# A change to a kernel

A Trainium2 kernel in raw Bass. Each change is traced through the code before it is run; then its result is given, and at the end why.

## The inputs

From the reference program:

~~~python
D_MODEL = 1024
BATCH = 1
SEQ = 512
DEPTH = 2
HEAD_DIM = 64
N_A_LAYERS = DEPTH // 2
N_B_LAYERS = DEPTH - N_A_LAYERS
MAIN_W = (3 * D_MODEL) // 4
DIFF_HEADS = MAIN_W // (2 * HEAD_DIM)
DIFF_W = DIFF_HEADS * 2 * HEAD_DIM
SB_HEADS = MAIN_W // HEAD_DIM
SB_W = SB_HEADS * HEAD_DIM
MEM_HEADS = 4
MEM_LEN = 256
MEM_W = D_MODEL - MAIN_W
MEM_HEAD_DIM = MEM_W // MEM_HEADS
MIX_W = DIFF_W + MEM_W
A_IN = 3 * DIFF_W + MEM_W + MIX_W
B_IN = SB_W + MEM_W + MIX_W
ROPE_DIM = HEAD_DIM // 4
ROPE_THETA = 500000.0
BLOCK = 128
EPS = 1e-6
CHUNK = 64
GM_WIDTH = 1024
GM_GROUPS = 4
GM_BLOCK = 128
MLA_HEADS = 8
MLA_NOPE = 128
MLA_ROPE = 64
MLA_VDIM = 128
MLA_QK_DIM = MLA_NOPE + MLA_ROPE
MLA_Q_RANK = 384
MLA_KV_RANK = 256
MLA_WIDTH = MLA_HEADS * MLA_VDIM
ROPE_THETA_2 = 10000.0
Q_BLOCK = 128
LRU_WIDTH = 1280
LRU_BLOCKS = 16
LRU_BW = LRU_WIDTH // LRU_BLOCKS
LRU_C = 8.0
CONV_W = 4
N_IN = sum(IN_SIZES)
_drawn_inputs = setup_inputs
def setup_inputs(seed=0):
    out = dict(first_inputs(seed))
    for name, value in second_inputs(seed + 1).items():
        if name != "x":
            out[name + "_2"] = value
    return out
def setup_inputs(seed=0):
    import zlib
    import numpy as np
    out = dict(_drawn_inputs(seed))
    spreads = {}
    factors = {'a_q_norm': 4.754,
     'a_k_norm': 4.111,
     'a_lambda_q1': 3.3,
     'a_lambda_k2': 8.0,
     'a_subln': 3.773,
     'kv_norm': 5.679,
     'b_norm': 5.498,
     'mem_norm': 8.0,
     'mem_q_norm': 8.0,
     'mem_k_norm': 8.0,
     'gm_ln_g_2': 40.288,
     'gm_ln_b_2': 42.424,
     'gm_bs_2': 36.8,
     'mla_q_norm_g_2': 23.371,
     'mla_kv_norm_g_2': 22.996,
     'lru_b_a_2': 64.0,
     'lru_b_x_2': 64.0,
     'post_norm_g_2': 23.032,
     'lru_conv_w_2': 4.9,
     'lru_conv_b_2': 8.0,
     'lru_w_a_2': 8.0,
     'lru_w_x_2': 8.0,
     'lru_lambda_2': 8.0,
     'w_proj_c_2': 4.444}
    for name, (base, spread) in spreads.items():
        noise = np.random.default_rng([zlib.crc32(name.encode()), seed]).standard_normal(out[name].shape)
        drawn = base * np.exp(spread * noise) if base else spread * noise
        out[name] = __import__('jax').numpy.asarray(drawn.astype(out[name].dtype))
    for name, factor in factors.items():
        out[name] = (out[name] * factor).astype(out[name].dtype)
    return out
~~~

## The kernel

This version passes the check below. Parts that the changes do not touch are left out, as marked.

~~~python
import math
import numpy as np
import concourse.bass as bass
from concourse import mybir
FP32 = mybir.dt.float32
FP32R = mybir.dt.float32r
INT32 = mybir.dt.int32
BF16 = mybir.dt.bfloat16
ACT = mybir.ActivationFunctionType
ALU = mybir.AluOpType
AX_X = mybir.AxisListType.X
P = 128
SEQ, DM = 512, 1024
KT = DM // P
TB = SEQ // P
HD = 64
# ... lines 17 to 21 left out
MH = 4
LAYERS = 2
LH = 8
QR, KVR = 3, 2
LW = 1280
LT = LW // P
LB = 80
# ... lines 29 to 39 stand in the diff
    out = []
    for l in range(2):
        out += names(f"mem{l}.k", 2) + names(f"mem{l}.v", 2)
    for s in ("a", "b"):
        if s == "a":
            out += names("a.q", MT) + names("a.k", MT) + names("a.v", 6)
        else:
# ... lines 47 to 49 left out
def branch_out(s, blocks):
    out, at = [], 0
    for d in range(KT):
        out.append(f"{s}.merge{d}")
        while at * 8 < blocks * (d + 1):
            out.append(f"{s}.proj{at}")
            at += 1
    return out
def layer_stream():
    out = names("cq", QR) + names("ckv", KVR) + ["kr"] + names("zb", LH) + names("uv", 2) + names("up", 7)
    out += branch_out("b", 8)
    out += names("gv", 8)
# ... lines 62 to 68 stand in the diff
SLOTS = NF + LAYERS * NL
def columns(parts):
    at, out = 0, {}
    for name, n in parts:
        out[name] = at
        at += n
    return out, at
FIRST_COLS, N_FIRST = columns([("a_norm", 8), ("kv_norm", 8), ("b_norm", 8), ("mem_norm", 16), ("a_q", 1),
                               ("a_k", 1), ("subln", 1), ("mem_q", 2), ("mem_k", 2), ("lam", 4)])
LAYER_COLS, N_LAYER = columns([("pre", 8), ("cq", QR), ("ckv", KVR), ("post", 8), ("conv", 4 * LT),
                               ("conv_b", LT), ("b_a", LT), ("b_x", LT), ("lam", LT)])
# ... lines 80 to 83 left out
class Signals:
# ... lines 85 to 88 left out
    def sem(self, kind):
        if kind not in self.sems:
            self.sems[kind] = self.nc.alloc_semaphore(f"{self.section}_{kind}")
            self.counts[kind] = 0
        return self.sems[kind]
    def mark(self, kind, *keys):
        sem = self.sem(kind)
        self.counts[kind] += 1
        for key in keys:
            self.plan[key, self.section] = (kind, self.counts[kind])
        return sem, 1
    def after(self, *key):
        if not self.rehearsed:
            return self.sem("rehearsal"), 1
        kind, count = self.rehearsed[key, self.section]
        return self.sem(kind), count
class Part:
    COUNTED = frozenset("job read sq sq_used sums sums_used std ln_var half_var_used std_used raw raw_used nrm nrm_used "
                        "turned turned_used gate gate_used score score_used max exp beta rest_of prob ptp pt unit mix "
# ... lines 108 to 112 left out
    def mark(self, kind, *keys):
        return self.signals.mark(kind, *[self.named(k) for k in keys])
    def after(self, *key):
        return self.signals.after(*self.named(key))
def build(nc, stream, x_in, mem_in, pos_in, const_in, tables_in, first_in, layer_in, rows_in, ws_in, out, plans):
    base = -(-nc.sbuf_base // 64) * 64
    cursor = [0]
    def place(name, at, shape, dt=FP32):
        size = int(np.prod(shape[1:]))
        assert base + 4 * (at + size) <= nc.sbuf_usable_end, name
        return nc.alloc_sbuf_tensor_at(name, shape, dt, offset=base + 4 * at)
    def sb(name, shape, dt=FP32):
        at = cursor[0]
        cursor[0] += -(-int(np.prod(shape[1:])) // 8) * 8
        return place(name, at, shape, dt)
# ... lines 128 to 135 left out
    lcols = sb("lcol", [P, LAYERS, N_LAYER])
    at_sq = cursor[0]
    sq = sb("sq", [P, 2, SEQ])
# ... lines 139 to 141 left out
    tmp = sb("tmp", [P, SEQ])
# ... lines 143 to 145 left out
    lam8 = sb("lam8", [P, 2, LT])
# ... lines 147 to 152 left out
    y = sb("y", [P, LT, 2, SEQ], FP32R)
    at_0 = cursor[0]
    at_1 = at_y + 2 * MT * SEQ + TB * MAIN
    km, vm = place("km", at_1, [P, 2, 2, MEM]), place("vm", at_1 + 1024, [P, 2, 2, MEM])
    qm, yf1 = place("qm", at_1 + 2048, [P, 2, SEQ]), place("yf1", at_1 + 3072, [P, KT, SEQ])
    memraw = place("memraw", at_1 + 7168, [P, KT, MEM])
    PT = 1664
    prob1, pt1 = place("prob1", at_raw, [P, 8, SEQ]), place("pt1", at_1 + 7168, [P, 2 * PT + 2 * P])
    pt3 = place("pt3", at_sq, [P, PT])
    q1, k1 = place("q1", at_y, [P, MT, SEQ]), place("k1", at_y + 3072, [P, MT, SEQ])
    v1 = place("v1", at_y + 6144, [P, TB, MAIN])
    yf2, kept = place("yf2", at_0, [P, KT, SEQ]), place("kept", at_0 + 4096, [P, SEQ])
    qr = place("qr", at_0 + 4608, [P, 4, SEQ])
    craw, prob2 = place("craw", at_0 + 6656, [P, QR + KVR, SEQ]), place("prob2", at_0 + 6656, [P, 4, SEQ])
    qn, kn = place("qn", at_h, [P, LH, SEQ]), place("kn", at_h + 4096, [P, LH, SEQ])
    pt2 = place("pt2", at_y, [P, 3 * PT])
    kr, v2 = place("kr", at_y + 5120, [P, SEQ]), place("v2", at_y + 5632, [P, TB, DM])
    merged = place("merged", at_0, [P, KT, SEQ])
    gv = place("gv", at_0 + 4608, [P, TB, DM])
    ws, bs = place("ws", at_0 + 8704, [P, 4, P]), place("bs", at_0 + 9216, [P, 4 * P])
# ... lines 173 to 178 stand in the diff
        return nc.alloc_psum_tensor(name, [P, SEQ], FP32)
    proj = [bank("proj0"), bank("proj1")]
    stat, turned = bank("stat"), bank("turned")
    score = [bank("score0"), bank("score1")]
    ptp, mix = bank("ptp"), bank("mix")
    apart = (score + proj, [ptp, turned])
    beside = (score + [turned, proj[1]], [ptp, ptp])
# ... lines 186 to 191 left out
    def lc(l, name, i=0):
        return lcols[:, l, LAYER_COLS[name] + i:LAYER_COLS[name] + i + 1]
# ... lines 194 to 199 left out
    layers_done = nc.alloc_semaphore("layers_done")
    cols_loaded = nc.alloc_semaphore("cols_loaded")
    rows_loaded = nc.alloc_semaphore("rows_loaded")
    stored = nc.alloc_semaphore("stored")
    signals = Signals(nc, "run", plans)
    first = Part(signals, "first")
    layers = [Part(signals, l) for l in range(LAYERS)]
# ... lines 207 to 212 stand in the diff
    def steps_of(kind):
        return [(t, e, i) for t, hs in enumerate(tiles_of(kind)) for i in range(TB) for e in range(len(hs))]
    def unit_of(kind, t, e):
        return t * len(tiles_of(kind)[0]) + e
    def lead(kind):
        return 3
    def run(kind, ahead, now, after):
        steps = steps_of(kind)
        for z in range(-max(d for _, d in ahead), len(steps) + max(d for _, d in after)):
# ... lines 222 to 240 left out
    def pt_cols(kind, u, kb, a, b):
        at = (SEQ if kind == "mem" else SEQ - P) * kb
        return pt_home(kind, u)[:, at + a:at + b]
    def pt_blocks(kind, u, i, nk):
        wide = SEQ if kind == "mem" else SEQ - P
        if nk == 1:
            return pt_home(kind, u)[:, i * P:i * P + P].unsqueeze(1)
        return pt_home(kind, u)[:, 0:nk * wide].rearrange("p (k q) -> p k q", k=nk)[:, :, i * P:i * P + P] \
            if i * P + P <= wide else pt_last(kind, u, nk, wide)
    def pt_last(kind, u, nk, wide):
        at = SEQ - wide
        return pt_home(kind, u)[:, at:at + nk * wide].rearrange("p (k q) -> p k q", k=nk)[:, :, wide - P:wide]
    def mix_of(kind, e):
        return stat if kind == "mla" and e else mix
# ... lines 255 to 262 left out
    class Counts:
        def __init__(self):
            self.n = dict.fromkeys(("job", "sq", "norm", "turn", "head", "step", "map", "unit", "tile", "gate"), 0)
        def next(self, what):
            self.n[what] += 1
            return self.n[what] - 1
    def sp_program(sp):
# ... lines 270 to 274 left out
        sp.dma_start(tmp[:, :].bitcast(INT32), pos_in[0:1, :].partition_broadcast(P)).then_inc(consts_loaded, 16)
# ... lines 276 to 284 left out
    def pool_program(pool):
        for p in range(SLOTS):
            pool.wait_ge(split_upper, p + 1)
            for a in range(0, SLOT, SLOT // 4):
                b = a + SLOT // 4
                ins = nc.gpsimd.tensor_tensor(lower[:, p % RING, a:b], raw_ring[:, p % RAWS, a:b],
                                              upper[:, p % RING, a:b].bitcast(FP32), ALU.subtract)
            ins.then_inc(split_lower, 1)
    def pe_program(pe):
        class Stream:
# ... lines 295 to 298 left out
            def slot(self, name):
                r = self.at[name] % RING
                return lambda a, b: (upper[:, r, a:b], lower[:, r, a:b])
            def need(self, name):
                p = self.at[name]
                if p not in self.seen:
                    assert p - self.gone < RING, name
                    self.seen.add(p)
                    pe.wait_ge(split_lower, p + 1)
            def finish(self, name):
                self.finish_at(self.at[name] + 1)
            def finish_at(self, p):
                self.done = p
        last_at = {}
        def hold(S, j, b):
            at = j % 2 if b < 2 else b
            if at in last_at:
                pe.wait_ge(*S.after("read", last_at[at]))
            last_at[at] = j
        def mm(o, lhsT, rhs, start, stop):
            return nc.tensor.matmul(o, lhsT, rhs, start=start, stop=stop)
        def products(o, lhsT, rhs, start, stop):
            first_ = nc.tensor.matmul(o, lhsT[0], rhs[0], start=start, stop=False)
            nc.tensor.matmul(o, lhsT[0], rhs[1], start=False, stop=False)
            return first_, nc.tensor.matmul(o, lhsT[1], rhs[0], start=False, stop=stop)
        def both(src, tile, a, b):
            return src[:, tile, 0, a:b], src[:, tile, 1, a:b]
        def release(W, ins):
            if W.done > W.gone:
                ins.then_inc(slots_used, W.done - W.gone)
                W.gone = W.done
        def job_units(S, C, W, pairs, cols=SEQ, at=None):
            j = C.next("job")
            at = j % 2 if at is None else at
            if at in last_at:
                pe.wait_ge(*S.after("read", last_at[at]))
            last_at[at] = j
            for n, (name, lhsT, rhs, key) in enumerate(pairs):
# ... lines 337 to 339 left out
                begun, ins = products(proj[at][:, 0:cols], lhsT, rhs, n == 0, n == len(pairs) - 1)
# ... lines 341 to 345 left out
            ins.then_inc(*S.mark("projected", ("job", j)))
        def job(S, C, W, pairs, cols=SEQ):
            for _ in job_units(S, C, W, pairs, cols):
                pass
# ... lines 350 to 355 left out
        def full(S, C, W, name, src, key, cols=SEQ, release_=True):
# ... lines 357 to 361 left out
        def tokens(S, C, W, slots, src, key, width, blocks, first_tile=0, reads=False):
            j0 = C.n["job"]
            per = SLOT // width
            for n, name in enumerate(slots):
                s = W.slot(name)
                W.need(name)
                for b in range(blocks):
# ... lines 369 to 371 left out
                    for k in range(per):
# ... lines 373 to 375 left out
                        begun, ins = products(o, both(src, tile, b * P, b * P + P), s(k * width, k * width + width),
# ... lines 377 to 379 left out
                    if n == len(slots) - 1:
                        ins.then_inc(*S.mark("projected", ("job", C.next("job"))))
                        plans["released", j0 + b] = W.gone
                    elif reads and b == blocks - 1:
                        ins.then_inc(*S.mark("tiles_read", ("tiles_read", n)))
                W.finish(name)
        def group(S, C, W, slots, src, key):
            j0 = C.n["job"]
            for k in range(KT):
                for b, name in enumerate(slots):
# ... lines 390 to 395 left out
                    begun, ins = products(token_bank(j0 + b, b)[:, :], s(k * P, k * P + P), both(src, k, 0, SEQ),
# ... lines 397 to 399 left out
                    if k == KT - 1:
                        ins.then_inc(*S.mark("projected", ("job", C.next("job"))))
                        plans["released", j0 + b] = W.gone
                        W.finish(name)
        def squares(S, C, weights, n, cols=SEQ, between=None):
# ... lines 405 to 409 left out
            for i in range(n):
# ... lines 411 to 413 left out
                pe.wait_ge(*S.after("sq", t))
                ins = mm(stat[:, 0:cols], weights, sq[:, t % 2, 0:cols], i == 0, i == n - 1)
                ins.then_inc(*S.mark("summed", ("sq_used", t), ("sums", m)))
        def turn(S, C, swap, n):
# ... lines 418 to 421 left out
            mm(turned[:, :], swap, nrm[:, n % 2, :], True, True).then_inc(*S.mark("turned", ("turned", m)))
        def heads(S, C, W, jobs, rotate, cols=SEQ, together=None):
# ... lines 424 to 448 left out
        def attention(S, C, kind, score_ops, value, after=(), gates=None):
# ... lines 450 to 452 left out
            for j in (1, 2):
                pe.wait_ge(*S.after("read", C.n["job"] - j))
            if C.n["turn"]:
                pe.wait_ge(*S.after("turned_used", C.n["turn"] - 1))
            def scores(z, t, e, i):
                if e:
                    return
                n, opened = keys(kind, i), []
# ... lines 461 to 466 left out
                for y_ in range(len(opened[0][1])):
                    for b, ops, mask in opened:
                        ins = mm(scores4[b % 4][:, 0:n], *ops[y_], y_ == 0, y_ == len(ops) - 1 and mask is None)
                        if mask is None:
                            ins.then_inc(*S.mark("scored", ("score", b)))
# ... lines 472 to 475 left out
            def now(z, t, e, i):
# ... lines 477 to 482 left out
                for kb in range(keys(kind, i) // P):
                    ins = nc.tensor.transpose(ptps[s % 2][:, kb * P:kb * P + P], src[:, kb * P:kb * P + P],
                                              c("ident"))
                ins.then_inc(*S.mark("transposed", ("ptp", s)))
# ... lines 487 to 493 left out
            late = []
            def mixing():
# ... lines 496 to 502 left out
                for kb in range(nk):
                    q0 = 0 if kind == "mem" else kb * P
                    for e in heads_:
                        u = u0 + unit_of(kind, t, e)
                        o = mix_of(kind, e)[0 if kind == "mla" else HD * e:P if width == P else HD * e + HD, q0:SEQ]
                        ins = mm(o, value(t, e, kb), pt_cols(kind, u, kb, q0, SEQ), kb == 0, kb == nk - 1)
                ins.then_inc(*S.mark("mixed", *[("unit", u0 + unit_of(kind, t, e)) for e in heads_], ("mix", tile)))
# ... lines 510 to 517 left out
        S, C = first, Counts()
        W = Stream()
# ... lines 520 to 572 left out
        for l in range(LAYERS):
# ... lines 574 to 587 left out
            def up(n0, n, first_in_):
                pairs = []
# ... lines 590 to 607 left out
            W.finish("up6")
# ... lines 609 to 611 left out
            def mla_ops(t, e, i, m, n):
                hd, lo = 2 * t + e, HD * e
                return [(qn[:, hd, i * P:i * P + P], kn[:, hd, 0:n]),
                        (qr[lo:lo + HD, t, i * P:i * P + P], kr[lo:lo + HD, 0:n])], mask_of("chunk")
            pe.wait_ge(*S.after("sums_used", C.n["norm"] - 1))
            attention(S, C, "mla", mla_ops, lambda t, e, kb: v2[:, kb, (2 * t + e) * P:(2 * t + e) * P + P])
            pe.wait_ge(*S.after("mix_used", C.n["tile"] - 1))
            def out_and_merge(s, blocks):
                for d in range(KT):
                    full(S, C, W, f"{s}.merge{d}", h, (lambda k: ("h2", k)) if s == "b" and d == 0 else None, release_=False)
                    pairs = []
                    for k in range(blocks):
                        n = blocks * d + k
                        w = W.slot(f"{s}.proj{n // 8}")
                        pairs.append((f"{s}.proj{n // 8}", w(n % 8 * P, n % 8 * P + P), both(y, k, 0, SEQ),
                                      ("y", s, k) if d == 0 else None))
                    job(S, C, W, pairs)
                    after = [f"{s}.proj{blocks * (d + 1) // 8}", f"{s}.merge{d + 1}"] if d < KT - 1 else []
                    W.finish_at(min([W.at[n] for n in after] or [W.at[f"{s}.proj{blocks - 1}"] + 1]))
# ... lines 631 to 633 left out
            def mixed_tokens(d):
# ... lines 635 to 638 left out
                for half in range(2):
                    row = bs_halves[0:1, half, d // 2 * P:d // 2 * P + P]
                    mm(score[d % 2][:, :].rearrange("p (n q) -> p n q", n=TB), one_row[0:1, :],
                       row.unsqueeze(1).broadcast_to((1, TB, P)), half == 0, False)
                for n in range(TB):
                    if d == 0:
                        pe.wait_ge(*S.after("gv", n))
                    ins = mm(score[d % 2][:, n * P:n * P + P], gv[:, n, d * P:d * P + P], ws[:, d // 2, :], False, n == TB - 1)
                ins.then_inc(*S.mark("scored", ("mixed_tokens", d)))
            for d in range(KT):
                full(S, C, W, f"u{d}", h, None)
                full(S, C, W, f"za{d}", h, None)
                if d:
                    mixed_tokens(d - 1)
            mixed_tokens(KT - 1)
# ... lines 654 to 676 stand in the diff
                squares(S, C, c("ones"), KT)
    def act_program(act):
        loaded = [None]
        def tables(name="natural_log_exp_and_others"):
            if loaded[0] != name:
                nc.scalar.preload_act_table_set(name)
                loaded[0] = name
# ... lines 684 to 691 left out
        def next_job(S, C):
            j = C.next("job")
            feed(plans["released", j] + RING)
            return j
        def squares(S, C, srcs, scale, cols=SEQ, jobs=False):
            if jobs:
                next_job(S, C)
            for i, (src, key) in enumerate(srcs):
                if jobs and i + 1 < len(srcs):
                    next_job(S, C)
                t = C.next("sq")
# ... lines 703 to 706 left out
                nc.scalar.activation(sq[:, t % 2, 0:cols], src, ACT.Square).then_inc(*S.mark("squared", ("sq", t)))
            root(S, C, scale, cols)
        def root(S, C, scale, cols=SEQ):
            m = C.next("norm")
            act.wait_ge(*S.after("sums", m))
            if m >= 2:
                act.wait_ge(*S.after("std_used", m - 2))
            tables()
            nc.scalar.activation(std[:, m % 2, 0:cols], stat[:, 0:cols], ACT.Ln, bias=small[:, 0:1], scale=scale)\
# ... lines 716 to 718 left out
            nc.scalar.activation(half_var[:, 0:cols], stat[:, 0:cols], ACT.Identity, bias=small[:, 1:2], scale=-0.5 * scale)\
# ... lines 720 to 723 left out
        def heads(S, C, n, cols=SEQ, together=False):
            for i in range(n + 1):
                if i < n:
                    j, k, t = next_job(S, C), C.next("head"), C.next("sq")
                    bank_ = token_bank(j, i if together and i < 4 else 0)
# ... lines 729 to 731 left out
                    nc.scalar.activation(raw[:, k % 2, 0:cols], bank_[:, 0:cols], ACT.Copy)\
# ... lines 733 to 735 left out
                    nc.scalar.activation(sq[:, t % 2, 0:cols], bank_[:, 0:cols], ACT.Square)\
                        .then_inc(*S.mark("squared", ("sq", t), ("read", j)))
                if i:
                    root(S, C, 1.0 / HD, cols)
        def take(S, C, dst, func=ACT.Copy, cols=SEQ, keys_=(), waits=(), block=0, bank_=None, used=True, **more):
            j = next_job(S, C)
            if func != ACT.Copy:
                loaded[0] = None
            act.wait_ge(*S.after("job", j))
            for key in waits:
                act.wait_ge(*S.after(*key))
            src = token_bank(j, block) if bank_ is None else bank_
            nc.scalar.activation(dst, src[:, 0:cols], func, **more)\
                .then_inc(*S.mark("taken", *([("read", j)] if used else []), *keys_))
        def take_gate(S, C, func, block=0):
            g = C.next("gate")
            take(S, C, gate[:, g % 2, :], func, keys_=[("gate", g)], block=block,
                 waits=[("gate_used", g - 2)] if g >= 2 else [])
        def attention(S, C, kind, after=((lambda t: None, 1),), gates=None):
# ... lines 755 to 759 left out
            def free(s):
                if s >= 4:
                    act.wait_ge(*S.after("ptp", s - 4))
# ... lines 763 to 770 left out
            def exps(z, t, e, i):
# ... lines 772 to 774 left out
                for m in range(maps(kind)):
                    b = b0 + z * maps(kind) + m
                    act.wait_ge(*S.after("max", b))
                    nc.scalar.activation(prob(s, m)[:, 0:n], scores4[b % 4][:, 0:n], ACT.Exp,
                                         bias=small[:, 16 + b % 4:17 + b % 4], scale=scale,
                                         accum_out=small[:, 20 + b % 4:21 + b % 4])\
                        .then_inc(*S.mark("exps", ("exp", b), ("score_used", b)))
            def now(z, t, e, i):
                s, u = C.next("step"), u0 + unit_of(kind, t, e)
                act.wait_ge(*S.after("ptp", s))
# ... lines 785 to 797 left out
            if kind in ("stick", "mem"):
                act.wait_ge(*S.after("std_used", C.n["norm"] - 1))
# ... lines 800 to 802 left out
        S, C = first, Counts()
# ... lines 804 to 809 left out
        nc.scalar.activation(small[:, 10:12], ptp[:, 0:2], ACT.Exp).then_inc(*S.mark("lam_exps", ("lam_exps",)))
# ... lines 811 to 817 left out
        for l, s in enumerate("ab"):
# ... lines 819 to 831 left out
            def mix_square(t):
                k = C.next("sq")
                act.wait_ge(*S.after("mix", t))
                if k >= 2:
                    act.wait_ge(*S.after("sq_used", k - 2))
                nc.scalar.activation(sq[:, k % 2, :], mix[:, :], ACT.Square)\
                    .then_inc(*S.mark("squared", ("sq", k)))
# ... lines 839 to 854 left out
        for l in range(LAYERS):
            S, loaded[0] = layers[l], None
            for n in range(QR + KVR):
                j, t = next_job(S, C), C.next("sq")
                bank_ = token_bank(j, n if n < 4 else 0)
                act.wait_ge(*S.after("job", j))
                nc.scalar.activation(craw[:, n, :], bank_[:, :], ACT.Copy)\
# ... lines 862 to 864 left out
                nc.scalar.activation(sq[:, t % 2, :], bank_[:, :], ACT.Square)\
                    .then_inc(*S.mark("squared", ("sq", t), ("read", j)))
# ... lines 867 to 869 left out
            def take_head():
                k = C.next("head")
                take(S, C, nrm[:, k % 2, :], keys_=[("nrm", k)], waits=[("nrm_used", k - 2)] if k >= head0 + 2 else [])
            take_head()
            for t in range(LH):
                take(S, C, yf2[:, t, :], ACT.Silu, keys_=[("silu", "b", t)])
            for g in range(2):
                for b in range(TB):
                    take(S, C, v2[:, b, g * 512:g * 512 + 512], keys_=[("values_ready",)], block=b)
            for t in range(LH // 2):
                take_head()
            for t in range(LH):
                take(S, C, qn[:, t, :])
            for t in range(LH):
                take(S, C, kn[:, t, :], keys_=[("heads_ready",)])
            attention(S, C, "mla")
            def out_and_merge():
                for d in range(KT):
                    take_gate(S, C, ACT.Sigmoid)
# ... lines 889 to 894 left out
            for g in range(2):
                for b in range(TB):
                    take(S, C, gv[:, b, g * 512:g * 512 + 512], keys_=[("gv_raw", b, g)], block=b)
            for b in range(TB):
                act.wait_ge(*S.after("gv_var", b))
                loaded[0] = None
                nc.scalar.activation(small[:, 34 + 4 * b:35 + 4 * b], small[:, 33 + 4 * b:34 + 4 * b], ACT.Sqrt,
                                     bias=small[:, 0:1]).then_inc(*S.mark("gv_root", ("gv_std", b)))
            for d in range(KT):
                take(S, C, raw[:, d % 2, :], keys_=[("u", d)], waits=[("u_used", d - 2)] if d >= 2 else [])
# ... lines 905 to 907 left out
            for t in range(LT):
                take(S, C, xpad[:, t % 2, 3:3 + SEQ], keys_=[("xraw", t)],
                     waits=[("xraw_used", t - 2)] if t >= 2 else [("u_used", KT - 1)])
            tables()
            lam = lcols[:, l, LAYER_COLS["lam"]:LAYER_COLS["lam"] + LT]
            nc.scalar.activation(lam8[:, 0, :], lam, ACT.Abs).then_inc(*S.mark("rates", ("rate0",)))
            act.wait_ge(*S.after("rate0"))
            nc.scalar.activation(lam8[:, 0, :], lam8[:, 0, :], ACT.Exp, scale=-1.0).then_inc(*S.mark("rates", ("rate1",)))
# ... lines 916 to 925 stand in the diff
                act.wait_ge(*S.after("gx", t))
                nc.scalar.activation(late[:, t, 0, :], state[:, t, :], ACT.Exp, scale=lam8[:, 1, t:t + 1])\
                    .then_inc(*S.mark("decay", ("a2", t)))
                act.wait_ge(*S.after("a2", t))
                nc.scalar.activation(state[:, t, :], state[:, t, :], ACT.Exp, scale=lam8[:, 0, t:t + 1])\
                    .then_inc(*S.mark("decay", ("a", t)))
            for t in range(LT):
                loaded[0] = None
                act.wait_ge(*S.after("rest", t))
                nc.scalar.activation(late[:, t, 0, :], late[:, t, 0, :], ACT.Sqrt)\
                    .then_inc(*S.mark("decay", ("mult", t)))
            for t in range(LT):
                take_gate(S, C, ACT.Silu, block=t if t < 4 else 0)
            out_and_merge()
            for d in range(KT):
                j, t = next_job(S, C), C.next("sq")
# ... lines 942 to 946 left out
                nc.scalar.activation(sq[:, t % 2, :], proj[j % 2][:, :], ACT.Square)\
                    .then_inc(*S.mark("squared", ("sq", t), ("read", j)))
            root(S, C, 1.0 / DM)
            if l < LAYERS - 1:
                squares(S, C, [(x[:, k, :], ("x", k)) for k in range(KT)], 1.0 / DM)
    def dve_program(dve):
        chain = [0]
        def link(S, ins, *keys_):
            chain[0] += 1
            ins.then_inc(*S.mark("vector", ("v", chain[0]), *keys_))
            dve.wait_ge(*S.after("v", chain[0]))
        step = link
        def inverse(S, C, cols=SEQ):
            m = C.next("norm")
# ... lines 961 to 969 left out
        def split(S, dst, src, *keys_):
            link(S, nc.vector.tensor_copy(dst[:, 0, :], src))
            link(S, nc.vector.tensor_tensor(dst[:, 1, :], src, dst[:, 0, :].bitcast(FP32), ALU.subtract), *keys_)
        def norm_in(S, C, dst, src, gain, tag, inv=None, cols=SEQ, keep=None, free=None):
            m, s = inv or inverse(S, C, cols)
            if keep is not None:
                link(S, nc.vector.tensor_copy(keep, s), ("std_used", m))
# ... lines 977 to 988 left out
            link(S, nc.vector.tensor_copy(kept[:, :], r), ("std_used", m))
        def rotate(S, C, n, dst, *keys_):
            m = C.next("turn")
            t = nrm[:, n % 2, :]
            dve.wait_ge(*S.after("turned", m))
# ... lines 994 to 996 left out
        def heads(S, C, dsts, gains, rotated, ready, cols=SEQ):
# ... lines 998 to 1009 left out
        def attention(S, C, kind, finish, aside=lambda z: None, gates=False):
# ... lines 1011 to 1063 left out
        def gated(S, dst, tile, *key):
            dve.wait_ge(*S.after("mix", tile))
            dve.wait_ge(*S.after("silu", *key))
            link(S, nc.vector.tensor_tensor(dst, mix[:, :], dst, ALU.mult), ("mix_used", tile))
        def gated_pair(S, t, tile):
            dve.wait_ge(*S.after("mix", tile))
# ... lines 1070 to 1073 left out
        S, C = first, Counts()
# ... lines 1075 to 1115 left out
        for l, s in enumerate("ab"):
# ... lines 1117 to 1122 left out
            else:
                inv = norm_in(S, C, h, x, lambda k: fc("kv_norm", k), ("kv",), keep=gate[:, 0, :])
                C.n["job"] += MT + 2 * TB
                last = C.n["job"] - 1
# ... lines 1127 to 1161 left out
        for l in range(LAYERS):
# ... lines 1163 to 1199 left out
            def out_and_merge(s):
                for d in range(KT):
# ... lines 1202 to 1208 left out
                    if s == "b":
                        step(S, nc.vector.tensor_tensor(merged[:, d, :], proj[j % 2][:, :], gate[:, g % 2, :], ALU.mult),
                             ("read", j), ("gate_used", g), ("merged", d))
                    else:
                        link(S, nc.vector.tensor_tensor(tmp[:, :], proj[j % 2][:, :], gate[:, g % 2, :], ALU.mult),
                             ("read", j), ("gate_used", g))
                        link(S, nc.vector.tensor_tensor(merged[:, d, :], merged[:, d, :], tmp[:, :], ALU.add),
# ... lines 1216 to 1218 left out
            link(S, nc.vector.memset(ws[HD:P, :, 0:HD], 0.0))
# ... lines 1220 to 1238 left out
            for d in range(KT):
# ... lines 1240 to 1243 left out
                link(S, nc.vector.tensor_tensor(tmp[:, :], score[d % 2][:, :], raw[:, d % 2, :], ALU.mult),
                     ("mixed_used", d), ("u_used", d))
                dve.wait_ge(*S.after("gate", g))
                link(S, nc.vector.tensor_tensor(tmp[:, :], tmp[:, :], gate[:, g % 2, :], ALU.mult), ("gate_used", g))
                split(S, y[:, d, :, :], tmp[:, :], ("y", "a", d))
            out_and_merge("a")
            link(S, nc.vector.memset(xpad[:, :, 0:3], 0.0), ("xpad_zero",))
            for t in range(LT):
                C.next("job")
                dve.wait_ge(*S.after("xraw", t))
                src, dst = xpad[:, t % 2, :], tmp[:, :]
                link(S, nc.vector.tensor_scalar(dst, src[:, 0:SEQ], lc(l, "conv", t), lc(l, "conv_b", t), ALU.mult, ALU.add))
                for k in range(1, 4):
                    link(S, nc.vector.scalar_tensor_tensor(out=dst, in0=src[:, k:k + SEQ], scalar=lc(l, "conv", LT * k + t),
                                                           in1=dst, op0=ALU.mult, op1=ALU.add),
                         *([("xraw_used", t)] if k == 3 else []))
                split(S, y[:, t, :, :], dst, ("xc", t))
            dve.wait_ge(*S.after("rate2"))
            lam = lcols[:, l, LAYER_COLS["lam"]:LAYER_COLS["lam"] + LT]
            link(S, nc.vector.tensor_scalar(lam8[:, 1, :], lam, -1.0, 0.0, ALU.mult, ALU.max))
            link(S, nc.vector.tensor_tensor(lam8[:, 0, :], lam8[:, 0, :], lam8[:, 1, :], ALU.add))
            link(S, nc.vector.tensor_scalar(lam8[:, 1, :], lam8[:, 0, :], -16.0, None, ALU.mult))
            link(S, nc.vector.tensor_scalar(lam8[:, 0, :], lam8[:, 0, :], -8.0, None, ALU.mult), ("rates",))
            j0 = C.n["job"]
# ... lines 1268 to 1277 stand in the diff
                link(S, nc.vector.tensor_scalar(m, m, -1.0, 1.0, ALU.mult, ALU.add))
                step(S, nc.vector.tensor_scalar(m, m, 0.0, None, ALU.max), ("rest", t))
            for t in range(LT):
                C.next("job")
                g = C.next("gate")
                dve.wait_ge(*S.after("mult", t))
                gx = late[:, t, 1, :]
                link(S, nc.vector.tensor_tensor(gx, gx, late[:, t, 0, :], ALU.mult))
                link(S, nc.vector.tensor_tensor_scan(state[:, t, :], state[:, t, :], gx, 0.0, ALU.mult, ALU.add))
                dve.wait_ge(*S.after("gate", g))
                link(S, nc.vector.tensor_tensor(tmp[:, :], state[:, t, :], gate[:, g % 2, :], ALU.mult),
                     ("gate_used", g))
                split(S, y[:, t, :, :], tmp[:, :], ("y", "c", t))
# ... lines 1291 to 1294 left out
            for d in range(KT):
                dve.wait_ge(*S.after("wo", d))
                link(S, scaled(mixed[:, d, :], mixed[:, d, :], lc(l, "post", d), sd))
                step(S, nc.vector.tensor_tensor(x[:, d, :], x[:, d, :], mixed[:, d, :], ALU.add), ("x", d), ("std_used", m))
            if l < LAYERS - 1:
                next_norm(S, C)
        dve.sem_inc(layers_done, 1)
    with nc.Block() as block:
        @block.sync
        def _(sp):
            sp_program(sp)
        @block.gpsimd
        def _(pool):
            pool_program(pool)
        @block.tensor
        def _(pe):
            pe_program(pe)
        @block.scalar
        def _(act):
            act_program(act)
        @block.vector
        def _(dve):
            dve_program(dve)
def constants():
    f = np.float32
    const = np.zeros((P, N_CONST), f)
    def put(name, a):
        const[:, CONST_COLS[name]:CONST_COLS[name] + a.shape[1]] = a
    i = np.arange(P)
    put("ident", np.eye(P, dtype=f))
    put("ones", np.ones((P, P), f))
    put("heads", (i[:, None] // HD == i[None] // HD).astype(f))
    swap = np.zeros((P, P), f)
    for a in range(P):
        if a % HD < 16:
            swap[a, a // HD * HD + (a % HD + 8) % 16] = 1
    put("swap_a", swap)
    put("swap_b", (i[None] == (i // HD * HD + (i % HD + 32) % HD)[:, None]).astype(f))
    put("causal", np.where(i[:, None] >= i[None], 0, NEG).astype(f))
    put("strict", np.where(i[:, None] > i[None], 0, NEG).astype(f))
# ... lines 1335 to 1340 left out
    tables = np.stack([np.cos(ang), np.sin(ang) * np.where(i % HD < 32, -1, 1)[:, None]], 1).astype(f)
    return const, tables
def full_tiles(w):
    n = w.shape[1] // P
    return w.reshape(KT, P, n, P).transpose(2, 1, 0, 3).reshape(n, P, SLOT)
def token_tiles(w):
    k, n = w.shape
    per = SLOT // n
    return w.reshape(k // P // per, per, P, n).transpose(0, 2, 1, 3).reshape(-1, P, SLOT)
def packed(blocks):
    out = np.zeros((-(-len(blocks) // 8), P, 8, P), np.float32)
    for n, b in enumerate(blocks):
        out[n // 8, :, n % 8] = b
    return out.reshape(-1, P, SLOT)
def cols(*vectors):
    return np.concatenate([np.asarray(v).reshape(-1, P).T for v in vectors], 1)
def lay_out(a):
    f = {}
    def put(into, prefix, tiles):
        for n, t in enumerate(tiles):
            into[f"{prefix}{n}"] = t
    for l in range(2):
        w = a["mem_w_kv"][l]
        put(f, f"mem{l}.k", full_tiles(w[:, :256]))
        put(f, f"mem{l}.v", token_tiles(w[:, 256:]))
    win, kv, bin_ = a["a_w_in"][0], a["w_kv_shared"], a["b_w_in"][0]
    both_maps = lambda w: w.reshape(DM, 2, DH, HD).transpose(0, 2, 1, 3).reshape(DM, 768)
    put(f, "a.q", full_tiles(both_maps(win[:, :768])))
    put(f, "a.k", full_tiles(both_maps(win[:, 768:1536])))
    put(f, "a.v", np.concatenate([token_tiles(win[:, 1536:2048]), token_tiles(win[:, 2048:2304])]))
    put(f, "a.qm", full_tiles(win[:, 2304:2560]))
    put(f, "a.gate", full_tiles(win[:, 2560:]))
    put(f, "a.out", full_tiles(a["a_w_out"][0]))
    put(f, "b.k", full_tiles(kv[:, :768]))
    put(f, "b.v", np.concatenate([token_tiles(kv[:, 768:1280]), token_tiles(kv[:, 1280:])]))
    put(f, "b.q", full_tiles(bin_[:, :768]))
    put(f, "b.qm", full_tiles(bin_[:, 768:1024]))
    put(f, "b.gate", full_tiles(bin_[:, 1024:]))
    put(f, "b.out", full_tiles(a["b_w_out"][0]))
    stream = [f[n] for n in FIRST]
    sizes = (1024, 1024, 1024, 384, 256, 64, 1024, 1280, 1280, 1024, 1024, 1024)
    for l in range(LAYERS):
        f = {}
        u, v, za, cq, ckv, kr, zb, xc, zc, ga, gb, gc = np.split(a["w_in_2"][l], np.cumsum(sizes)[:-1], axis=1)
        put(f, "cq", full_tiles(cq))
        put(f, "ckv", full_tiles(ckv))
        f["kr"] = full_tiles(np.concatenate([kr, kr], 1))[0]
        uq = a["mla_w_uq_2"][l].reshape(QR, P, LH, 192)
        ukv = a["mla_w_ukv_2"][l].reshape(KVR, P, LH, 256)
        for g in range(2):
            f[f"uv{g}"] = ukv[:, :, 4 * g:4 * g + 4, 128:].transpose(1, 0, 2, 3).reshape(P, SLOT)
        blocks = [uq[k, :, 2 * t:2 * t + 2, 128:].reshape(P, P) for t in range(LH // 2) for k in range(QR)]
        blocks += [uq[k, :, t, :128] for t in range(LH) for k in range(QR)]
        blocks += [ukv[k, :, t, :128] for t in range(LH) for k in range(KVR)]
        put(f, "up", packed(blocks))
        put(f, "zb", full_tiles(zb))
# ... lines 1397 to 1416 stand in the diff
        put(f, "wo", full_tiles(a["w_out_2"][l]))
        stream += [f[n] for n in LAYER]
    twice = lambda v: np.concatenate([v, v])
    first_cols = cols(a["a_norm"][0], a["kv_norm"], a["b_norm"][0], a["mem_norm"], twice(a["a_q_norm"][0]),
                      twice(a["a_k_norm"][0]), a["a_subln"][0], twice(a["mem_q_norm"][0]), twice(a["mem_q_norm"][1]),
# ... lines 1422 to 1429 stand in the diff
                         np.broadcast_to(a["gm_bs_2"][:, None], (LAYERS, P, 4, P))], 2)
    const, tables = constants()
    return {
        "stream": np.stack(stream),
        "x_in": a["x"][0].reshape(SEQ, KT, P).transpose(2, 1, 0),
        "mem_in": a["mem"][0].reshape(MEM, KT, P).transpose(2, 1, 0),
        "pos_in": a["positions"].astype(np.int32),
        "const_in": const, "tables_in": tables, "first_in": first_cols, "layer_in": layer_cols,
# ... lines 1438 to 1442 left out
def kernel(**inputs):
    import concourse.bacc as bacc
    from concourse.bass_utils import run_bass_kernel_spmd
    arrays = {n: np.ascontiguousarray(v) for n, v in lay_out({n: np.asarray(v) for n, v in inputs.items()}).items()}
    plans = {}
    for _ in range(2):
        nc = bacc.Bacc("TRN2", target_bir_lowering=False, num_devices=1)
        aps, out = make(nc, arrays)
        build(nc, *aps, out, plans)
    r = run_bass_kernel_spmd(nc, [arrays], core_ids=[0])
    return r.results[0]["out"].transpose(2, 1, 0).reshape(1, SEQ, DM)
~~~

## The check

Each version is built for the chip and then run in the instruction-level simulator with its race detector on. The run must end, and the outputs must be finite and agree with the reference within bounds. A version can fail by a data race, a semaphore race, a deadlock, NaN or inf, wrong values, a read of memory that it has not written, or a refusal by the build. The simulator fills memory that was never written with NaN and refuses most reads of bytes that still belong to an earlier tile. The race detector takes semaphore waits and drains, with what follows from them, as order. Queue order serves between TensorE's matmuls and transposes, except in the row-tile case below; on another engine it does not order a compute instruction's write after an earlier compute instruction's read, whatever the distance. It also counts as data races, when nothing orders them, two engines on one PSUM bank and 32-partition quadrant, reads included; two matmuls from different row tiles of one tiling mode into one bank and quadrant; and two Pool instructions in which different Q7 cores both read or both write the same 16 partitions, the cores being counted from each operand's start partition. A wait on an engine's compute instruction covers its earlier compute instructions. Most reads of SBUF or PSUM bytes last written under another tensor's name are refused, padding included.

## Change 1, to the kernel above

~~~diff
--- before.py
+++ after.py
@@ -29,11 +29,18 @@
 EPS = 1e-6
 LAMBDA_INIT = 0.8 - 0.6 * math.exp(0.0)
 SLOT = 1024
+TERMS = [(0, 0), (0, 1), (1, 0)]
 RAWS, RING = 2, 5
 NEG = -1.0e30
-GATE_BLOCKS = [(i, o) for o in range(LT) for i in range(LT)
-               if any(max(i * P, b * LB) < min(i * P + P, b * LB + LB)
-                      and max(o * P, b * LB) < min(o * P + P, b * LB + LB) for b in range(LW // LB))]
+def lru_channel(t, p):
+    at, k = 8 * (t // 5), t % 5
+    if k == 4:
+        return (at + 4 + p // 32) * LB + 48 + p % 32
+    if k % 2:
+        return (at + k) * LB + p if p < LB else (at + 4 + k) * LB + p - LB
+    return (at + 4 + k) * LB + p if p < 48 else (at + k) * LB + p - 48
+LRU = np.array([lru_channel(t, p) for t in range(LT) for p in range(P)])
+ACROSS = [(0, 0), (0, 2), (1, 0), (1, 2)]
 def names(prefix, n):
     return [f"{prefix}{i}" for i in range(n)]
 def first_stream():
@@ -62,7 +69,7 @@
     for c in range(KT):
         out += [f"u{c}", f"za{c}"]
     out += branch_out("a", 8)
-    out += names("xc", LT) + names("lg", 7) + names("zc", LT) + branch_out("c", LT)
+    out += names("xc", LT) + names("lg", 4) + names("zc", LT) + branch_out("c", LT)
     return out + names("wo", KT)
 FIRST, LAYER = first_stream(), layer_stream()
 NF, NL = len(FIRST), len(LAYER)
@@ -173,6 +180,7 @@
     bs_halves, one_row = place("bs_halves", at_raw + 1024, [P, 2, 4 * P], FP32R), place("one_row", at_var, [P, P], FP32R)
     rows = place("rows", at_y + 8 * 2 * SEQ, [P, 2, DM])
     xpad, state = place("xpad", at_raw, [P, 2, 1024]), place("state", at_0 + 4608, [P, LT, SEQ])
+    ig = place("ig", at_sq, [P, 4, SEQ])
     late = place("late", at_y, [P, LT, 2, SEQ])
     mixed = place("mixed", at_0 + 4608, [P, KT, SEQ])
     def bank(name):
@@ -207,6 +215,8 @@
     N_CONSTS = 6
     def token_bank(j, b):
         return proj[j % 2] if b < 2 else score[b - 2]
+    def lru_bank(j, n):
+        return token_bank(j, n % 8) if n % 8 < 4 else [ptp, mix, turned, stat][n - 4]
     def tiles_of(kind):
         return {"diff": [[u] for u in range(DH)], "stick": [[2 * t, 2 * t + 1] for t in range(MT)],
                 "mem": [[2 * t, 2 * t + 1] for t in range(2)], "mla": [[2 * t, 2 * t + 1] for t in range(LH // 2)]}[kind]
@@ -654,23 +664,68 @@
             out_and_merge("a", KT)
             for t in range(LT):
                 full(S, C, W, f"xc{t}", h, None)
-            for t in range(LT):
-                mine = [n for n, (_, o) in enumerate(GATE_BLOCKS) if o == t]
+            def lru_gates(half):
+                def block(k):
+                    name = f"lg{2 * half + k // 8}"
+                    W.need(name)
+                    return W.slot(name)(k % 8 * P, k % 8 * P + P)
+                def opened(n):
+                    j = C.next("job")
+                    hold(S, j, n if n < 8 else n - 8)
+                    return j, lru_bank(j, n)[:, :]
+                t0 = 5 * half
                 for g in range(2):
-                    at = 2 * mine[0] + g * len(mine)
-                    pairs = []
-                    for k, n in enumerate(mine):
-                        w = W.slot(f"lg{(at + k) // 8}")
-                        pairs.append((f"lg{(at + k) // 8}", w((at + k) % 8 * P, (at + k) % 8 * P + P), both(y, GATE_BLOCKS[n][0], 0, SEQ),
-                                      ("xc", GATE_BLOCKS[n][0])))
-                    job(S, C, W, pairs)
-                    if (at + len(mine)) // 8 > at // 8:
-                        W.finish(f"lg{(at + len(mine)) // 8 - 1}")
-            W.finish("lg6")
+                    jobs = []
+                    for k in range(4):
+                        w = block(5 * g + k)
+                        jobs.append(opened(4 * g + k))
+                        if g == 0:
+                            pe.wait_ge(*S.after("xc", t0 + k))
+                        begun, _ = products(jobs[k][1], w, both(y, t0 + k, 0, SEQ), True, False)
+                        if k == 0:
+                            release(W, begun)
+                        plans["released", jobs[k][0]] = W.gone
+                    w = block(5 * g + 4)
+                    if g == 0:
+                        pe.wait_ge(*S.after("xc", t0 + 4))
+                    for term, (u, v) in enumerate(TERMS):
+                        for k, (j, bank_) in enumerate(jobs):
+                            rows_ = slice(32 * k, 32 * k + 32)
+                            ins = mm(bank_, w[u][rows_, :], y[rows_, t0 + 4, v, :], False, term == 2)
+                            if term == 2:
+                                ins.then_inc(*S.mark("projected", ("job", j)))
+                W.finish(f"lg{2 * half}")
+                jobs = [opened(8), opened(9)]
+                def across(pairs, start, stop):
+                    for n, (g, k) in pairs:
+                        w = block(12 + n)
+                        for term, (u, v) in enumerate(TERMS):
+                            for low in range(2):
+                                rows_ = slice(HD * low, HD * low + HD)
+                                j, bank_ = jobs[(g + low) % 2]
+                                last = stop and (n, term) == (pairs[-1][0], 2)
+                                ins = mm(bank_, w[u][rows_, :], y[rows_, t0 + k + low, v, :],
+                                         start and (n, term) == (pairs[0][0], 0), last)
+                                if start and (n, term, low) == (pairs[0][0], 0, 0):
+                                    release(W, ins)
+                                    for j, _ in jobs:
+                                        plans["released", j] = W.gone
+                                if last:
+                                    ins.then_inc(*S.mark("projected", ("job", j)))
+                pairs = list(enumerate(ACROSS))
+                across(pairs[0:2], True, False)
+                for g, (j, bank_) in enumerate(jobs):
+                    products(bank_, block(10 + g), both(y, t0 + 4, 0, SEQ), False, False)
+                across(pairs[2:4], False, True)
+                W.finish(f"lg{2 * half + 1}")
+            for half in range(2):
+                lru_gates(half)
             group(S, C, W, names("zc", 4), h, None)
             for t in range(4, LT):
                 full(S, C, W, f"zc{t}", h, None)
             out_and_merge("c", LT)
+            for at in range(4, 8):
+                pe.wait_ge(*S.after("read", last_at.pop(at)))
             squares(S, C, c("ones"), KT,
                     between=lambda d: full(S, C, W, f"wo{d}", h, (lambda k: ("merged", k)) if d == 0 else None))
             if l < LAYERS - 1:
@@ -916,10 +971,17 @@
             act.wait_ge(*S.after("rate1"))
             nc.scalar.activation(lam8[:, 0, :], lam8[:, 0, :], ACT.Ln, bias=1.0).then_inc(*S.mark("rates", ("rate2",)))
             act.wait_ge(*S.after("rates"))
-            for t in range(LT):
-                take(S, C, state[:, t, :], ACT.Sigmoid, keys_=[("r", t)], bias=lc(l, "b_a", t))
-                take(S, C, sq[:, t % 2, :], ACT.Sigmoid, keys_=[("ig", t)], waits=[("gx", t - 2)] if t >= 2 else [],
-                     bias=lc(l, "b_x", t))
+            act.wait_ge(*S.after("std_used", C.n["norm"] - 1))
+            for half in range(2):
+                t0 = 5 * half
+                for n in range(10):
+                    t = t0 + (n % 4 if n < 8 else 4)
+                    bank_ = lru_bank(C.n["job"], n)
+                    if n in (0, 1, 2, 3, 8):
+                        take(S, C, state[:, t, :], ACT.Sigmoid, keys_=[("r", t)], bias=lc(l, "b_a", t), bank_=bank_)
+                    else:
+                        take(S, C, ig[:, t % 4, :], ACT.Sigmoid, keys_=[("ig", t)],
+                             waits=[("gx", t - 4)] if t >= 4 else [], bias=lc(l, "b_x", t), bank_=bank_)
             tables()
             for t in range(LT):
                 act.wait_ge(*S.after("r", t))
@@ -1268,10 +1330,10 @@
             C.n["job"] += 2 * LT
             for t in range(LT):
                 dve.wait_ge(*S.after("ig", t))
-                dve.wait_ge(*S.after("job", j0 + 2 * min(t + 1, LT - 1) + 1))
+                dve.wait_ge(*S.after("job", j0 + 10 * (t // 5) + 9))
                 link(S, nc.vector.tensor_tensor(tmp[:, :], y[:, t, 0, :].bitcast(FP32), y[:, t, 1, :].bitcast(FP32),
                                                 ALU.add))
-                link(S, nc.vector.tensor_tensor(late[:, t, 1, :], sq[:, t % 2, :], tmp[:, :], ALU.mult), ("gx", t))
+                link(S, nc.vector.tensor_tensor(late[:, t, 1, :], ig[:, t % 4, :], tmp[:, :], ALU.mult), ("gx", t))
             for t in range(LT):
                 m = late[:, t, 0, :]
                 dve.wait_ge(*S.after("a2", t))
@@ -1397,20 +1459,25 @@
         put(f, "gv", np.concatenate([token_tiles(v[:, :512]), token_tiles(v[:, 512:])]))
         put(f, "u", full_tiles(u))
         put(f, "za", full_tiles(za))
-        put(f, "xc", full_tiles(xc))
-        put(f, "zc", full_tiles(zc))
-        wide = []
-        for name in ("lru_w_a_2", "lru_w_x_2"):
-            w = np.zeros((LW, LW), np.float32)
-            for b in range(LW // LB):
-                w[b * LB:b * LB + LB, b * LB:b * LB + LB] = a[name][l, b]
-            wide.append(w)
+        put(f, "xc", full_tiles(xc[:, LRU]))
+        put(f, "zc", full_tiles(zc[:, LRU]))
         blocks = []
-        for t in range(LT):
+        for half in range(2):
+            at = [slice(P * (5 * half + t), P * (5 * half + t) + P) for t in range(5)]
+            wide = []
+            for name in ("lru_w_a_2", "lru_w_x_2"):
+                w = np.zeros((LW, LW), np.float32)
+                for b in range(LW // LB):
+                    w[b * LB:b * LB + LB, b * LB:b * LB + LB] = a[name][l, b]
+                wide.append(w[LRU][:, LRU])
             for w in wide:
-                blocks += [w[i * P:i * P + P, o * P:o * P + P] for i, o in GATE_BLOCKS if o == t]
+                blocks += [w[at[t], at[t]] for t in range(4)]
+                blocks.append(np.concatenate([w[at[4], at[t]][32 * t:32 * t + 32] for t in range(4)], 0))
+            blocks += [w[at[4], at[4]] for w in wide]
+            blocks += [np.concatenate([wide[(g + low) % 2][at[k + low], at[4]][HD * low:HD * low + HD] for low in range(2)], 0)
+                       for g, k in ACROSS]
         put(f, "lg", packed(blocks))
-        for s, g, w in (("a", ga, a["w_proj_a_2"][l]), ("b", gb, a["w_proj_b_2"][l]), ("c", gc, a["w_proj_c_2"][l])):
+        for s, g, w in (("a", ga, a["w_proj_a_2"][l]), ("b", gb, a["w_proj_b_2"][l]), ("c", gc, a["w_proj_c_2"][l][LRU])):
             put(f, s + ".merge", full_tiles(g))
             n = w.shape[0] // P
             put(f, s + ".proj", packed([w[k * P:k * P + P, d * P:d * P + P] for d in range(KT) for k in range(n)]))
@@ -1422,8 +1489,8 @@
                       twice(a["mem_k_norm"][0]), twice(a["mem_k_norm"][1]), twice(a["a_lambda_q1"][0]),
                       twice(a["a_lambda_k1"][0]), twice(a["a_lambda_q2"][0]), twice(a["a_lambda_k2"][0]))
     layer_cols = np.stack([cols(a["pre_norm_g_2"][l], a["mla_q_norm_g_2"][l], a["mla_kv_norm_g_2"][l],
-                                a["post_norm_g_2"][l], a["lru_conv_w_2"][l], a["lru_conv_b_2"][l], a["lru_b_a_2"][l],
-                                a["lru_b_x_2"][l], a["lru_lambda_2"][l]) for l in range(LAYERS)], 1)
+                                a["post_norm_g_2"][l], a["lru_conv_w_2"][l][:, LRU], a["lru_conv_b_2"][l][LRU], a["lru_b_a_2"][l][LRU],
+                                a["lru_b_x_2"][l][LRU], a["lru_lambda_2"][l][LRU]) for l in range(LAYERS)], 1)
     rows = np.stack([np.stack([a["gm_ln_g_2"][l], a["gm_ln_b_2"][l]]) for l in range(LAYERS)])
     rows = np.broadcast_to(rows[:, None], (LAYERS, P, 2, DM))
     ws = np.concatenate([a["gm_ws_2"].transpose(0, 3, 1, 2),
~~~

### Trace

1. The hunks, in order.
- Constants: `TERMS`, the permutation `LRU` and `ACROSS` replace `GATE_BLOCKS`.
- Stream: `lg` goes from 7 slots to 4.
- New `ig`, [P, 4, SEQ] at `at_sq`.
- `lru_bank`: n 0, 1, 8, 9 give `proj[j % 2]`; 2, 3 give `score`; 4 to 7 give `ptp`, `mix`, `turned`, `stat`.
- PE: `lru_gates`, ten jobs a half, with 32-row and 64-row matmuls; four `read` waits before `squares`.
- ACT: a `std_used` wait, ten takes a half, `ig[:, t % 4]`.
- DVE: waits on job `j0 + 10 * (t // 5) + 9`, reads `ig`.
- Host: permuted weights, columns and gate blocks.

2. Is `LRU` a permutation, and are the products complete? In half 0, tile 0 holds block 4 channels 0–47 (rows 0–47) and block 0. Tile 1 holds block 1 and block 5 channels 0–47 (rows 80–127). Tiles 2 and 3 repeat this with blocks 6, 2 and 3, 7. Tile 4 holds channels 48–79 of blocks 4–7, 32 rows each. The count is 4·80 + 4·48 + 128 = 640.
Output tile k < 4 needs itself and rows 32k to 32k+32 of tile 4: blocks `5 * g + k` and `5 * g + 4`. Output tile 4 needs itself (blocks 10, 11), the low rows of tiles 0 and 2, and the high rows of tiles 1 and 3. `ACROSS` gives:
- (0,0): tile 0 low to job 8, tile 1 high to job 9.
- (0,2): tile 2 low to job 8, tile 3 high to job 9.
- (1,0): tile 0 low to job 9, tile 1 high to job 8.
- (1,2): tile 2 low to job 9, tile 3 high to job 8.

The host picks `wide[(g + low) % 2]` and PE picks `jobs[(g + low) % 2]`, so job 8 gets gate a and lands in `state`. Blocks total 5+5+2+4 = 16 a half, two slots, four in all. `xc`, `zc`, conv, biases, lambda and `w_proj_c` rows all take `LRU`. The values agree.

3. Accumulation. Jobs 0–7 open with `products(..., True, False)` over 128 partitions. In `across`, `start` is true at (n, term) = (0, 0) for both `low`, one per bank. Each group owns its bank, so no start clears another group's bits.

4. Operands. The 32-row slices start at partitions 0, 32, 64, 96 for both `w[u]` and `y`. The Trainium skill, "TensorE: Matmul & The Clock Gate", lists those four as row positions taken from the operands' start. Output is 512 fp32 columns, one bank.

5. Bank reuse. `hold` for n = 8 waits `read` of j0 (same parity), n = 9 of j0+1, and j0+10 of j0+8. Half 1 at 2–7 waits half 0's reads. In half 0, keys 4–7 are absent from `last_at`, so nothing waits there. Are those banks' earlier readers ordered? They were last read in the "mla" attention by ACT and DVE. PE has since waited on ACT's `read` of `xc` jobs and on DVE's `("xc", t)`, both later on those engines, and a wait on an engine's compute instruction covers its earlier compute instructions. DVE's `mixed_used` reads of `score` precede `("xc", t)` as well. Afterwards `last_at.pop(at)` guards `stat` before `squares` and the other three for the next layer. The holds of `group` are left out.

6. `ig`. It spans 2048 words: `sq` and 1024 words after it, whose allocation lines are left out. `wait_ge(*S.after("std_used", ...))` orders it after the last `std` read, and the `job` waits cover PE's `sq` reads. Slots run 0,1,2,3,0 then 1,2,3,0,1; t = 4 waits `gx` 0, t = 8 waits `gx` 4, t = 9 waits `gx` 5. Each slot is written as `ig` before DVE's `("ig", t)` wait passes. ACT rewrites `sq` and `std` only after waiting `("gx", t)` for every t. Nothing is left open in the printed lines.

7. Cycles? `gx` 0 needs job j0+9, which needs the reads of j0 and j0+1, taken earlier by ACT. The take of j0+9 waits `gx` 0, which is then available. Job j0+11 waits that read. `gx` 5 needs j0+19, which needs the reads of j0+10 and j0+11, both ahead of ACT's n = 9. Job counts are 20 on PE, 20 on ACT, and `2 * LT` on DVE. For slots, `lg0` is released on the first `across` matmul and `lg1` on half 1's first `begun`; at `zc3`, `gone` is at least `lg3`, a distance of 4, under `RING`. No cycle forms.

8. DVE's wait. In the last term `low` = 0 goes to `jobs[1]`, so j0+9 is marked before j0+8. One matmul is therefore uncovered by DVE's wait: term (1, 0), reading `y[64:128, t0 + 3, 0, :]`. Does DVE overwrite it? DVE writes `late[:, t, 1, :]`, the v = 1 plane, and only reads plane 0. Plane 0 is overwritten by ACT's `late[:, t, 0, :]`, after ACT's take waited job j0+8. The last v = 1 reads (term 1) precede the j0+9 mark. The gap is harmless.

9. Row tiles. In the 32-row loop, tile k writes bank k only. In `across`, job 8's bank gets rows 0–63 in `pairs[0:2]` and rows 64–127 in `pairs[2:4]`; job 9's bank gets the reverse. No semaphore wait lies between, since `lg1` is already in `seen`. Is this two row tiles of one mode in one bank, unordered? The Trainium skill, "PSUM — Partial Sum Buffer", forbids different row tiles in one bank at the same time and leaves the ordering to software. Between the two sets stands `products(bank_, block(10 + g), ..., False, False)`: three full 128-row matmuls into each bank. The low tile and the full matmul are not row tiles of one mode, so the check's queue order holds for that pair, and again from the full matmul to the high tile. Each bank's successive writers are thus ordered pair by pair, and the full matmuls occupy every row group in between. Whether the detector chains the two orders the Trainium skill does not say.

10. Weighing. Steps 2–8 found no fault. The riskiest new access is the high-row `mm(bank_, w[u][rows_, :], ...)` of `across(pairs[2:4], False, True)` into a bank that the low row tile wrote. The line that closes it is the full-array `products` placed between the two calls. If that chain is not accepted, a data race is met on every schedule; a refusal of the row slice at partition 96 ranks behind it. The forecast is a pass, with moderate confidence.

Verdict before the run: it passes the check (chance of passing: 57 in 100).

### Result

The version failed with a data race.

~~~text
PsumBankConflict: PSUM bank conflict (core 0): PE WRITE(proj1) and the earlier PE WRITE(proj1) both use PSUM bank 1, partitions 0-31, and nothing orders them: the earlier instruction is PE instruction #5093 and engine PE is only synchronized with PE instructions through #5055. PSUM collision: two Tensor Engine matmuls from different row tiles (stationary operands at SBUF partitions 64 and 0, tiling mode 64x128) write the same PSUM bank quadrant (partitions 0-127 and 0-127) without ordering. The PE array runs different row tiles of one tiling mode concurrently; on trn2 this is NRT error 1004 (PSUM_COLLISION) at 4 or more fp32 columns per matmul and silently wrong sums at 1-2 columns.
Prior Instruction I-8990 :  PE Matmult out=[dt.float32@proj1_set:[[512, 128], [1, 512]]] in=[dt.float32r@y_68_set+658432:[[10240, 64], [1, 512]], dt.float32r@lower_51_set+328320:[[5120, 64], [1, 128]]] start_tensor_calc=False stop_tensor_calc=False tile_size=(64, 128) tile_position=(64, 0) 
Current Instruction I-8997 :  PE Matmult out=[dt.float32@proj1_set:[[512, 128], [1, 512]]] in=[dt.float32r@y_68_set:[[10240, 64], [1, 512]], dt.float32r@upper_50_set+768:[[5120, 64], [1, 128]]] start_tensor_calc=False stop_tensor_calc=False tile_size=(64, 128) tile_position=(0, 0) 
~~~

## Trying a fix

Both writes go to `proj1`, the bank of `jobs[1]`. The earlier one, #5093, is pair n = 1, term 2, `low` = 1: `lower` block 13 at column 640, partition 64, y tile 3. The current one is n = 2, term 0, `low` = 0: `upper` block 14 at column 768, partition 0, y tile 0. PE has synchronised itself only through #5055. The six full-array `products` fill the gap from I-8990 to I-8997, but step 9's pairwise queue order through them does not order the two 64x128 row tiles. The change's second call, `across(pairs[2:4], False, True)`, sets it off by swapping row tiles in both banks. PE must wait for the first call's completion. Marking its last matmul covers both banks, and waiting after the full products leaves them free to issue. The patch serves both halves.

~~~diff
--- before.py
+++ after.py
@@ -713,8 +713,10 @@
                                 if last:
                                     ins.then_inc(*S.mark("projected", ("job", j)))
+                    return ins
                 pairs = list(enumerate(ACROSS))
-                across(pairs[0:2], True, False)
+                across(pairs[0:2], True, False).then_inc(*S.mark("crossed", ("crossed", half)))
                 for g, (j, bank_) in enumerate(jobs):
                     products(bank_, block(10 + g), both(y, t0 + 4, 0, SEQ), False, False)
+                pe.wait_ge(*S.after("crossed", half))
                 across(pairs[2:4], False, True)
                 W.finish(f"lg{2 * half + 1}")
~~~

The wait covers every row-tile matmul of the first call in both banks before the opposite row tiles are issued. The marked matmul carries no other increment, and it precedes the wait in PE order, so no cycle forms. Each later `crossed` increment is ordered after the previous wait. New risks are one more semaphore and the left-out `named`, which likely accepts a new key. A fault in the left-out layout around `ig` could still be hidden. A pass is likely. Chance of passing: 86 in 100.

The patched version passed the check.

The pass confirms that PE's wait on the first call's completion is the missing order, and that the left-out `named` takes the new key, as the try guessed; the patched version was not run on a chip. The patch cures the fault in both halves and keeps the whole change. It gives up only issuing the second call before the first call's last matmul completes, and costs one semaphore.

## Why change 1 failed

The rule is in the check's description and in the message: queue order serves between TensorE instructions except across row tiles, and two row tiles of one tiling mode in one bank and quadrant need the order of a semaphore wait or a drain. Before the change these banks held gate products over all 128 rows, so they saw no row tiles there. The Trainium skill, "PSUM — Partial Sum Buffer", gives error 1004 for overlapping row tiles; whether the full matmuls between prevent overlap on a chip is unsettled.

The trace in hindsight. Step 9 found the place and noted "No semaphore wait lies between", then closed it with "Each bank's successive writers are thus ordered pair by pair". Queue order does serve for each neighbouring pair; the fault is in the conclusion drawn. The step assumed that queue order from the row tile to the full matmul, and from the full matmul to the other row tile, chains into an order between the two tiles. The check's description gives "what follows from them" only to semaphore waits and drains, and makes no exception for matmuls in between. Step 9 left open whether the detector chains the two orders, yet step 10 used the chain as "The line that closes it".

The first pair reported is in job 9's bank, high tile then low, not the high-row write into job 8's bank that step 10 named; the same rule covers both. The second suspicion, the row slice at partition 96, stands unchanged in the patched version, which passed.

Of the deciding steps, 2, 3 and 7 hold. Step 8's "only reads plane 0" holds for the `gx` loop alone: DVE's later `("rest", t)` loop writes `late[:, t, 0, :]` too, but only after waiting `("a2", t)`, so the step's conclusion stands.

To carry over. When a change writes one PSUM bank and quadrant from row tiles at different start partitions in the same tiling mode, list each bank's tile positions in issue order and look for a semaphore wait that covers the earlier tile, or a drain, before the position changes. The race detector does not accept full-array matmuls in between as that order.
